# A change to a kernel

A Trainium2 kernel in raw Bass. Each change is traced through the code before it is run; then its result is given, and at the end why.

## The inputs

From the reference program:

~~~python
D_MODEL = 1024
BATCH = 1
SEQ = 256
DEPTH = 2
CHUNK = 64
Q_BLOCK = 128
HEAD_DIM = 64
ATTN_HEADS = D_MODEL // 128
CONV_GROUPS = D_MODEL // 256
HGRN_HEADS = D_MODEL // 256
CONV_WIDTH = 3
ATTN_W = ATTN_HEADS * HEAD_DIM
CONV_C = CONV_GROUPS * HEAD_DIM
HGRN_W = HGRN_HEADS * HEAD_DIM
D_MIX = ATTN_W + CONV_C + HGRN_W
IN_SIZES = (ATTN_W, ATTN_W, ATTN_W, ATTN_HEADS,
            CONV_C, CONV_C, CONV_C,
            HGRN_W, HGRN_W, HGRN_W, HGRN_W)
D_IN = sum(IN_SIZES)
IN_SPLITS = [int(v) for v in np.cumsum(IN_SIZES)[:-1]]
D_FF = (7 * D_MODEL) // 2
N_EXPERTS = 8
TOP_K = 2
N_DENSE = (DEPTH + 1) // 2
N_MOE = DEPTH // 2
EPS = 1e-6
FORGET_BIAS_MEAN = 3.0
MASK_VALUE = -1e30
MASK_LOG_DECAY = -1e4
TINY = 1e-30
GRID_W = 64
A_HEADS = 8
A_KV_HEADS = 2
A_GROUP = A_HEADS // A_KV_HEADS
A_HEAD_DIM = 64
AXIAL_THETA = 10000.0
B_HEADS = 8
B_QK_DIM = 32
B_V_DIM = 2 * B_QK_DIM
B_ROT_DIM = B_QK_DIM // 4
ROPE_THETA = 500000.0
C_HEADS = 8
C_Q_RANK = 384
def setup_inputs(seed=0):
    out = dict(first_inputs(seed))
    for name, value in second_inputs(seed + 1).items():
        if name != "x":
            out[name + "_2"] = value
    return out
def setup_inputs(seed=0):
    import zlib
    import numpy as np
    out = dict(_drawn_inputs(seed))
    spreads = {}
    factors = {'hgrn_lb_logits': 6.948,
     'moe_router_b': 4.407,
     'ln1_g_2': 6.103,
     'a_q_norm_2': 8.0,
     'a_k_norm_2': 8.0,
     'b_lambda_2': 5.302,
     'b_subln_2': 8.0,
     'c_q_norm_2': 8.0,
     'c_kv_norm_2': 8.0,
     'ln2_g_2': 3.248,
     'final_g_2': 2.739}
    for name, (base, spread) in spreads.items():
        noise = np.random.default_rng([zlib.crc32(name.encode()), seed]).standard_normal(out[name].shape)
        drawn = base * np.exp(spread * noise) if base else spread * noise
        out[name] = __import__('jax').numpy.asarray(drawn.astype(out[name].dtype))
    for name, factor in factors.items():
        out[name] = (out[name] * factor).astype(out[name].dtype)
    return out
~~~

## The kernel

This version passes the check below. Parts that the changes do not touch are left out, as marked.

~~~python
import itertools
from contextlib import ExitStack
import numpy as np
import concourse.bass as bass
from concourse import mybir
F32 = mybir.dt.float32
F32R = mybir.dt.float32r
ACT = mybir.ActivationFunctionType
ALU = mybir.AluOpType
AX = mybir.AxisListType.X
P = 128
S = 256
NT = S // P
# ... lines 14 to 28 left out
LEVELS = 8
# ... lines 30 to 33 left out
NE = 8
D_FF2 = 4096
G2 = D_FF2 // UC
NOPE, ROT = 64, 32
QW = NOPE + ROT
MIX1 = 17
MIX2 = 37
U_FIRST = 2 * MIX1 + 3 * G1
# ... lines 42 to 47 stand in the diff
U_SECOND = U_FIRST + U_MOE
U_ALL = U_SECOND + 2 * (MIX2 + 2 * G2)
MOE_ORDER = [0, 1, 2, 3]
for n in range(1, NG):
    MOE_ORDER += [PER_G * n + i for i in range(4)] + [PER_G * (n - 1) + i for i in (4, 5)]
MOE_ORDER += [PER_G * (NG - 1) + i for i in (4, 5)]
# ... lines 54 to 65 left out
    def next(self, k=1):
        self.n += k
        return self.n
# ... lines 69 to 71 left out
    def next(self, sem, k=1):
        return self.of.setdefault(sem.name, Count()).next(k)
# ... lines 74 to 76 left out
    def __init__(self, pair, value, place, dst, keys=S, bias=None, decay=None, less=None):
        self.pair, self.value, self.place, self.dst = pair, value, place, dst
# ... lines 79 to 83 left out
def build(nc, io):
    ctx = ExitStack()
    with ctx:
# ... lines 87 to 92 left out
        hi_ready, lo_ready, unit_used = sem("hi_ready"), sem("lo_ready"), sem("unit_used")
# ... lines 94 to 121 left out
        logits_done, logits_taken, logits_less, logits_exped, rank_ready, gates_ready, slots_done, slots_ready, slots_shifted = (
# ... lines 123 to 130 left out
        places_turned, places_taken, slot_gates_done, slot_gates_taken = (
            sem(n) for n in ("places_turned", "places_taken", "slot_gates_done", "slot_gates_taken"))
        moe_silu, moe_mult, moe_turned, moe_hi, moe_lo, out_hi, out_lo, scattered, expert_added = (
# ... lines 134 to 149 left out
        top = (nc.sbuf_base + 63) // 64 * 64
# ... lines 151 to 157 left out
        class Region:
            def __init__(self, start):
                self.top = start
            def put(self, name, shape, dtype=F32):
                t = at(name, shape, self.top, dtype)
                self.top += rows(shape)
                return t
        base = Region(top)
        raw = [base.put(f"raw{i}", [P, UNIT]) for i in range(RAW)]
        whi = [base.put(f"whi{i}", [P, UNIT], F32R) for i in range(SPLIT)]
# ... lines 168 to 173 stand in the diff
        at_hlo = base.top
        hlo = base.put("hlo", [P, DK, S], F32R)
        v2 = base.put("v2", [P, DEPTH, V2N])
        vx = base.put("vx", [P, 8 + 64 + 8 + 64])
        selT = base.put("selT", [16, DK, P], F32R)
        ident = base.put("ident", [P, P])
        ones = base.put("ones", [P, P])
        epsc = base.put("epsc", [P, 1])
        rs = base.put("rs", [16, S])
        rs_hi = at("rs_hi", [16, S], base.top, F32R)
        rs_lo = at("rs_lo", [16, S], base.top + 4 * S, F32R)
        small = base.put("small", [P, 512])
        qs1 = base.put("qs1", [P, 1])
        selw = base.put("selw", [P, DK, 16])
        stat = base.put("stat", [P, PB, 8])
        overflow = base.put("overflow", [1, 1], mybir.dt.int32)
        rstd = base.put("rstd", [P, S])
# ... lines 191 to 194 left out
        PS = ctx.enter_context(nc.psum_tensor("PS", [P, 8, 512], F32))
        def banks(b, n):
            return PS[:, b:b + n, :].rearrange("p b c -> p (b c)")
        def pair(t, i):
            return t[:, 2 * i:2 * i + 2, :].rearrange("p t s -> p (t s)")
# ... lines 200 to 262 left out
        pm = rm.put("pm", [P, NE, S], F32R)
# ... lines 264 to 268 left out
        places = rm.put("places", [P, NT, NE, P], F32R)
# ... lines 270 to 280 left out
        gates = small[:, 32:48]
        gsl = small[:, 400:408]
# ... lines 283 to 310 left out
        end2 = r.top
        r = Region(at_qk)
        qc = r.put("qc", [P, NH, S])
        kc = r.put("kc", [P, NH, S])
        r = Region(rp.top)
# ... lines 316 to 319 left out
        end2 = max(end2, r.top)
        r = Region(soft)
        rl = [r.put(f"rl{i}", [P, 512]) for i in range(3)]
        bhi = [r.put(f"bhi{i}", [P, 2, S], F32R) for i in range(3)]
        blo = [r.put(f"blo{i}", [P, 2, S], F32R) for i in range(3)]
        fin = ra.top, rh.top, ry.top, rm.top, end2, r.top
# ... lines 326 to 331 stand in the diff
            a, b = V1[name]
            return v1[:, l, a:b]
        def vec2(l, name):
            a, b = V2[name]
            return v2[:, l, a:b]
        def column(v):
# ... lines 338 to 404 left out
        def sync_program(sp):
# ... lines 406 to 415 left out
            for j in range(DK // 2):
                sp.dma_start(xT[:, 2 * j:2 * j + 2, :], io["xT"][:, 2 * j:2 * j + 2, :]).then_inc(x_loaded[j], 16)
# ... lines 418 to 426 left out
            sp.wait_ge(expert_added, 4 * NE)
            flag = sp.value_load(overflow[0:1, 0:1], min_val=0, max_val=1)
            with sp.If(flag > 0):
                for r in range(1, ROUNDS):
                    with sp.Fori(0, NE) as e:
                        for i in range(PER_G * GE):
                            n = (r - 1) * U_MOE + i
                            sp.wait_ge(over_used, e * (PER_G * GE) + (n + 1))
# ... lines 435 to 445 left out
        def scalar_program(act):
            C = Counts()
            stream = Count()
            fillers = []
            def after(sem, k=1):
                act.wait_ge(sem, C.next(sem, k))
            def step(ins):
                ins.then_inc(act_chain, 1)
                act.wait_ge(act_chain, C.next(act_chain))
            def split_hi(s):
                act.wait_ge(raw_landed[s % RAW], 16 * (s // RAW + 1))
                if s >= SPLIT:
                    act.wait_ge(unit_used, s - SPLIT + 1)
                act.activation(whi[s % SPLIT][:], raw[s % RAW][:], ACT.Copy).then_inc(hi_ready, 1)
            def take():
                s = stream.next() - 1
                if s + LEAD < U_ALL:
                    split_hi(s + LEAD)
                return s + 1
            def x_pair(i, j):
                if i == 4:
                    act.wait_ge(expert_added, 4 * (NE - 1) + j + 1)
# ... lines 468 to 471 left out
            def square(j):
                act.activation(hT[:, 2 * j:2 * j + 2, :], xT[:, 2 * j:2 * j + 2, :], ACT.Square).then_inc(squared, 1)
# ... lines 474 to 484 left out
            def root(bank, columns=False):
# ... lines 486 to 489 left out
                act.activation(rstd[:], PS[:, bank, 0:S], ACT.Sqrt, bias=epsc[:], scale=1.0 / D).then_inc(rooted, 1)
            def split_normed():
                for j in range(DK // 2):
                    after(h_scaled)
                    act.activation(hhi[:, 2 * j:2 * j + 2, :], hT[:, 2 * j:2 * j + 2, :], ACT.Copy).then_inc(h_hi, 1)
# ... lines 495 to 505 left out
            def take_out(filled):
                if filled:
                    f, used = filled
# ... lines 509 to 525 left out
            def attention(jobs, pbs, pts, fill_every=1, halves=(), early=None, behind=None):
# ... lines 527 to 529 left out
                for n in range(len(jobs) + 2):
# ... lines 531 to 547 left out
                    if n >= 2 and jobs[n - 2].value:
                        after(mixed)
                        act.activation(jobs[n - 2].dst, PS[:, 6, 0:2 * P].rearrange("p (t q) -> p t q", t=2),
                                       ACT.Copy).then_inc(mixed_out, 1)
                        C.next(mixed_out)
                    if 1 <= n <= len(jobs) and jobs[n - 1].value:
# ... lines 554 to 558 left out
                        act.activation(pts[k % 2][:, :, 0:kb, :], tp[:, :, 0:kb, :], ACT.Copy).then_inc(pt_ready, 1)
# ... lines 560 to 563 left out
            def first_mixer(l):
# ... lines 565 to 584 left out
                act.activation(flat(rk), PS[:, 4, :], ACT.Copy).then_inc(rk_ready, 1)
# ... lines 586 to 595 left out
                act.activation(dq[:], PS[:, 5, 0:NT * NH].rearrange("p (t h) -> p t h", t=NT),
                               ACT.Copy).then_inc(decay_taken, 1)
                act.activation(nd_hi[:], PS[0:NH, 4, 0:S], ACT.Copy, scale=-1.0).then_inc(decay_taken, 1)
# ... lines 599 to 608 left out
                act.activation(aX.rearrange("p (b s) -> p b s", b=2), PS[:, 0:2, 0:2 * P], ACT.Copy).then_inc(cross_taken, 1)
                out_of(6, flat(cb))
                after(hgrn_done)
                act.activation(pair(yT, 3), PS[:, 5, :], ACT.Copy).then_inc(hgrn_taken, 1)
# ... lines 613 to 620 left out
                def split_y(j):
                    act.activation(yhi[:, 2 * j:2 * j + 2, :], yT[:, 2 * j:2 * j + 2, :], ACT.Copy).then_inc(y_hi, 1)
# ... lines 623 to 647 left out
            def out_to_router():
# ... lines 649 to 651 left out
                for j in range(DK // 2):
# ... lines 653 to 656 left out
                    act.activation(xg[:, 2 * j, :], xT[:, 2 * j, :], ACT.Copy, scale=gain(2 * j)).then_inc(gained_act, 1)
            def router():
                after(logits_done)
                act.activation(rs[0:NE, :], PS[0:NE, 0, 0:S], ACT.Copy).then_inc(logits_out, 1)
# ... lines 661 to 665 left out
                ex = small[:, 32:48].rearrange("p (t e) -> p t e", t=NT)
                after(logits_less)
                act.activation(ex, ex, ACT.Exp).then_inc(logits_exped, 1)
                token_rows(1)
            def token_rows(t):
                act.activation(rows_hi_T[:, t, :], banks(4 + 2 * t, 2), ACT.Copy, scale=rcol[:, t:t + 1]).then_inc(rows_hi, 1)
            def cum_exp():
                after(cum_done)
                act.activation(qe[:].rearrange("p g l s -> p (g l s)"), banks(0, 4), ACT.Exp).then_inc(cum_exped, 1)
            def swiglu():
                def up(g):
# ... lines 677 to 684 left out
                    act.activation(ahi[i][:], sil[i][:].rearrange("p (t s) -> p t s", t=2), ACT.Copy).then_inc(ff_hi, 1)
# ... lines 686 to 690 left out
                split_all_x(2)
            def routed(r):
                for i in range(16):
                    es, k, b = slice(4 * (i // DK), 4 * (i // DK) + 4), i % DK, i % 4 * 2
                    after(gathered_hi)
# ... lines 696 to 702 stand in the diff
                    used = take()
                    if n == 1:
                        turn()
                    act.wait_ge(unit_used, used)
                    act.activation(msil[:], PS[:, 2 + 2 * (n % 2), :], ACT.Silu).then_inc(moe_silu, 1)
                    take()
# ... lines 709 to 721 stand in the diff
                    after(moe_turned)
                    act.activation(mahi[:].rearrange("p f s -> p (f s)"), PS[:, 6, :], ACT.Copy).then_inc(moe_hi, 1)
                up(0)
                for n in range(1, NG):
                    up(n)
                    down(n - 1)
                    turn()
                down(NG - 1)
            def over_round(r):
                routed(r)
                act.wait_ge(places_taken, r + 1)
                act.wait_ge(taken_act, 16 * (r + 1))
                with act.Fori(0, NE) as e:
                    act.activation(xshi[:].rearrange("p k s -> p (k s)"),
                                   xghi[:, bass.ds(e, 1), :, :].rearrange("p a k s -> p (a k s)").bitcast(F32),
                                   ACT.Copy).then_inc(over_tokens, 1)
                    act.activation(pms[:], pm[:, bass.ds(e, 1), :].rearrange("p a s -> p (a s)").bitcast(F32),
                                   ACT.Copy).then_inc(over_tokens, 1)
                    for g in range(GE):
                        n = (r - 1) * NG + g
                        act.wait_ge(over_used, e * (PER_G * GE) + (PER_G * n + 2 + 1))
                        act.activation(msil[:], PS[:, 2, :], ACT.Silu).then_inc(over_silu, 1)
                        act.wait_ge(over_turned, e * GE + (n + 1))
                        act.activation(mahi[:].rearrange("p f s -> p (f s)"), PS[:, 6, :], ACT.Copy).then_inc(over_hi, 1)
                    act.wait_ge(over_used, e * (PER_G * GE) + ((r - 1) * U_MOE + PER_G * GE + 1))
                    act.activation(ohi[:], banks(0, 2), ACT.Copy).then_inc(over_out_hi, 1)
                    act.wait_ge(over_added, e * 4 + ((r - 1) * NE * 4 + 4))
            def second_mixer(l):
# ... lines 750 to 765 left out
                act.activation(va[:].rearrange("p t c -> p (t c)"), PS[:, 4, 0:S], ACT.Copy).then_inc(va_ready, 1)
# ... lines 767 to 775 left out
                act.activation(yahi[:], y2[:, 0:4, :], ACT.Copy).then_inc(y_hi, 1)
# ... lines 777 to 781 left out
                act.activation(chi[:], cc[:, 0:5, :], ACT.Copy).then_inc(latent_hi, 1)
                after(rope_done)
                act.activation(kc[NOPE:QW, :, :], cc[NOPE:QW, 5:6, :].to_broadcast([ROT, NH, S]),
                               ACT.Copy).then_inc(kr_ready, 1)
                fill(len(fillers))
                take()
                act.activation(hhi[:, 0:4, :], y2[:, 4:8, :], ACT.Copy).then_inc(y_hi, 1)
                for i in range(2):
                    act.wait_ge(unit_used, take())
# ... lines 791 to 793 left out
                used = take()
                after(keys_done)
                act.activation(kc[0:NOPE, :, :], banks(4, 4).rearrange("p (h s) -> p h s", s=S)[0:NOPE, :, :],
                               ACT.Copy).then_inc(drained, 1)
                act.wait_ge(unit_used, used)
                act.activation(vc[:].rearrange("p t c -> p (t c)"), banks(0, 2), ACT.Copy).then_inc(drained, 1)
# ... lines 800 to 802 left out
                def latent_hi_of(c):
                    act.wait_ge(mixed_out, C.now(mixed_out))
                    act.activation(hhi[:, 4 + 2 * c:6 + 2 * c, :], y2[:, 8 + 2 * c:10 + 2 * c, :],
                                   ACT.Copy).then_inc(y_hi, 1)
# ... lines 807 to 817 left out
            def relu_ffn(l):
                def up(g):
# ... lines 820 to 824 left out
                    act.activation(bhi[i][:], rl[i][:].rearrange("p (t s) -> p t s", t=2), ACT.Copy).then_inc(ff_hi, 1)
# ... lines 826 to 853 left out
            with act.If(flag > 0):
                act.wait_ge(expert_added, 4 * NE)
# ... lines 856 to 862 left out
        def vector_program(dve):
            C = Counts()
            stream = Count()
            fillers = []
            def after(sem, k=1):
                dve.wait_ge(sem, C.next(sem, k))
            def step(ins):
                ins.then_inc(dve_chain, 1)
                dve.wait_ge(dve_chain, C.next(dve_chain))
            def split_lo(s):
                dve.wait_ge(hi_ready, s + 1)
                dve.tensor_tensor(wlo[s % SPLIT][:], raw[s % RAW][:], whi[s % SPLIT][:].bitcast(F32),
                                  ALU.subtract).then_inc(lo_ready, 1)
            def take():
                s = stream.next() - 1
                if s + LEAD < U_ALL:
                    split_lo(s + LEAD)
                return s + 1
            def split_x(i, j):
                gain = norm_gain(i)
                hi, lo, taken, done = (hhi, hlo, h_hi, h_ready) if i % 2 else (uhi[i // 4], ulo[i // 4], u_hi, u_ready)
# ... lines 884 to 986 left out
            def attention(jobs, pbs, fill_every=1, halves=(), early=None, behind=None):
# ... lines 988 to 990 left out
                for n in range(len(jobs) + 2):
# ... lines 992 to 1011 left out
                    if n < len(halves) and halves[n][2] == 0:
                        used = take()
# ... lines 1014 to 1069 left out
            def first_mixer(l):
# ... lines 1071 to 1073 left out
                used = take()
# ... lines 1075 to 1114 left out
                dve.scalar_tensor_tensor(out=nd_lo[:], in0=PS[0:NH, 4, 0:S], scalar=-1.0, in1=nd_hi[:].bitcast(F32),
                                         op0=ALU.mult, op1=ALU.subtract).then_inc(decay_rest, 1)
# ... lines 1117 to 1141 left out
                def split_y(j):
                    ts = slice(2 * j, 2 * j + 2)
                    after(y_hi)
                    dve.tensor_tensor(ylo[:, ts, :], yT[:, ts, :], yhi[:, ts, :].bitcast(F32),
                                      ALU.subtract).then_inc(y_split, 1)
# ... lines 1147 to 1162 left out
            def add_to_x(j):
                out = pair(xT, j)
                dve.tensor_tensor(out, out, PS[:, j, :], ALU.add).then_inc(x_added, 1)
            def out_to_x(i):
                take()
                used = take()
                for j in range(DK // 2):
                    if j % 2:
                        dve.wait_ge(unit_used, used + j // 2)
# ... lines 1172 to 1180 left out
            def sums_to_x(i):
                used = take()
                for j in range(DK // 2 + 1):
                    if j < DK // 2 - 1:
                        after(bank_done)
                    if j == DK // 2 - 1:
                        dve.wait_ge(unit_used, used)
# ... lines 1188 to 1195 left out
            def swiglu():
                def up(g):
                    i = g % 2
                    used = take()
                    if g == 0:
                        inverse()
                    dve.wait_ge(unit_used, used)
                    scaled(4 + 2 * i, sil[i][:]).then_inc(gate_scaled, 1)
                    used = take()
                    after(silu_done)
                    step(dve.tensor_tensor(by_token(sil[i][:]), by_token(sil[i][:]), over_tiles(rstd[:], NT), ALU.mult))
                    dve.wait_ge(unit_used, used)
                    dve.tensor_tensor(sil[i][:], sil[i][:], PS[:, 5 + 2 * i, :], ALU.mult).then_inc(act_mult, 1)
                    after(ff_hi)
                    dve.tensor_tensor(alo[i][:], sil[i][:].rearrange("p (t s) -> p t s", t=2),
                                      ahi[i][:].bitcast(F32), ALU.subtract).then_inc(ff_ready, 1)
# ... lines 1212 to 1216 left out
            def out_to_router():
                gain = norm_gain(3)
                take()
                used = take()
                for j in range(DK // 2):
                    if j % 2:
                        dve.wait_ge(unit_used, used + j // 2)
# ... lines 1224 to 1233 left out
            def token_rows(t):
                after(rows_hi)
                dve.scalar_tensor_tensor(out=rows_lo_T[:, t, :], in0=banks(4 + 2 * t, 2), scalar=rcol[:, t:t + 1],
                                         in1=rows_hi_T[:, t, :].bitcast(F32), op0=ALU.mult,
                                         op1=ALU.subtract).then_inc(rows_ready, 1)
# ... lines 1239 to 1241 left out
            ex = small[:, 32:48].rearrange("p (t e) -> p t e", t=NT)
# ... lines 1243 to 1245 left out
            def router():
# ... lines 1247 to 1257 left out
                dve.tensor_tensor(ex, lg, m.unsqueeze(2).to_broadcast([P, NT, NE]), ALU.subtract).then_inc(logits_less, 1)
                mine = lg.unsqueeze(3).to_broadcast([P, NT, NE, NE])
                other = lg.unsqueeze(2).to_broadcast([P, NT, NE, NE])
                earlier = vx[:, 80:144].rearrange("p (e j) -> p e j", e=NE).unsqueeze(1).to_broadcast([P, NT, NE, NE])
                dve.tensor_tensor(gt, other, mine, ALU.is_gt)
                step(dve.tensor_tensor(eq, other, mine, ALU.is_equal))
                step(dve.tensor_tensor(eq, eq, earlier, ALU.mult))
                step(dve.tensor_tensor(gt, gt, eq, ALU.add))
                step(dve.tensor_reduce(rank, gt, AX, ALU.add))
# ... lines 1267 to 1271 left out
                dve.tensor_tensor(slots.rearrange("p (t e) -> p t e", t=NT), cnt, rank, ALU.mult).then_inc(slots_shifted, 1)
                after(slots_shifted)
            def gating():
                dve.tensor_scalar(overflow[:], most, float(P), None, ALU.is_gt).then_inc(flag_ready, 1)
                after(logits_exped)
# ... lines 1277 to 1283 stand in the diff
                    dve.tensor_scalar(sl, slots, float(-P * r), None, ALU.add).then_inc(slots_shifted, 1)
                    after(slots_shifted)
                def place(es):
                    shape = [P, NT, NE // 2, P]
                    slot_of = sl.rearrange("p (t e) -> p t e", t=NT)[:, :, es]
                    dve.tensor_tensor(places[:, :, es, :], iota[:].unsqueeze(1).unsqueeze(1).to_broadcast(shape),
                                      slot_of.unsqueeze(3).to_broadcast(shape), ALU.is_equal).then_inc(places_ready, 1)
                place(slice(0, 4))
# ... lines 1292 to 1296 left out
                for i in range(16):
                    es, k, b = slice(4 * (i // DK), 4 * (i // DK) + 4), i % DK, i % 4 * 2 + 1
                    if i == 4:
                        place(slice(4, 8))
                    if i == 6 and r == 0:
                        gating()
                    after(gathered)
                    dve.tensor_copy(xglo[:, es, k, :], PS[:, b, :].rearrange("p (e s) -> p e s",
                                                                             e=4)).then_inc(taken_dve, 1)
# ... lines 1306 to 1316 stand in the diff
                    for i in range(4):
                        if n == 1 and i == 2:
                            turn()
                        if n % GE == 2 and n > GE and 1 <= i <= 2:
                            expert_to_x(e - 1, 1 + i)
                        if n or i < 3:
                            used = take()
                    after(moe_silu)
                    dve.wait_ge(unit_used, used + (n == 0))
                    dve.scalar_tensor_tensor(out=mact[:], in0=msil[:], scalar=gsl[:, e:e + 1],
                                             in1=PS[:, 3 + 2 * (n % 2), :], op0=ALU.mult,
                                             op1=ALU.mult).then_inc(moe_mult, 1)
                    if n == 0:
# ... lines 1330 to 1336 stand in the diff
                            after(out_hi)
                            dve.tensor_tensor(olo[:, cs], PS[:, c, :], ohi[:, cs].bitcast(F32),
                                              ALU.subtract).then_inc(out_lo, 1)
                    elif n % GE == GE - 1:
                        after(out_hi)
                        dve.tensor_tensor(olo[:], banks(0, 2), ohi[:].bitcast(F32), ALU.subtract).then_inc(out_lo, 1)
                def turn():
                    after(moe_hi)
                    dve.tensor_tensor(malo[:].rearrange("p f s -> p (f s)"), PS[:, 6, :],
                                      mahi[:].rearrange("p f s -> p (f s)").bitcast(F32),
                                      ALU.subtract).then_inc(moe_lo, 1)
                up(0)
                for n in range(1, NG):
                    up(n)
                    if n % GE == 1 and n > 1:
                        expert_to_x(n // GE - 1, 0)
                        expert_to_x(n // GE - 1, 1)
                    down(n - 1)
# ... lines 1355 to 1361 stand in the diff
                if r == 1:
                    dve.tensor_copy(small[0:1, 440:441], small[0:1, 384:385]).then_inc(over_used, 1)
                with dve.Fori(0, NE) as e:
                    dve.tensor_copy(gs1[:], gsl[:, bass.ds(e, 1)])
                    dve.tensor_copy(xslo[:].rearrange("p k s -> p (k s)"), xglo[:, bass.ds(e, 1), :, :].rearrange(
                        "p a k s -> p (a k s)").bitcast(F32)).then_inc(over_tokens, 1)
                    dve.wait_ge(over_tokens, e * 3 + ((r - 1) * NE * 3 + 3))
                    for g in range(GE):
                        n = (r - 1) * NG + g
                        dve.wait_ge(over_silu, e * GE + (n + 1))
                        dve.wait_ge(over_used, e * (PER_G * GE) + (PER_G * n + 4 + 1))
                        dve.scalar_tensor_tensor(out=mact[:], in0=msil[:], scalar=gs1[:], in1=PS[:, 3, :], op0=ALU.mult,
                                                 op1=ALU.mult).then_inc(over_mult, 1)
                        dve.wait_ge(over_hi, e * GE + (n + 1))
                        dve.tensor_tensor(malo[:].rearrange("p f s -> p (f s)"), PS[:, 6, :],
                                          mahi[:].rearrange("p f s -> p (f s)").bitcast(F32),
                                          ALU.subtract).then_inc(over_lo, 1)
                    dve.wait_ge(over_out_hi, e + ((r - 1) * NE + 1))
                    dve.tensor_tensor(olo[:], banks(0, 2), ohi[:].bitcast(F32), ALU.subtract).then_inc(over_out_lo, 1)
                    for q in range(4):
                        dve.wait_ge(over_scattered, e * 4 + ((r - 1) * NE * 4 + q + 1))
                        dve.tensor_tensor(pair(xT, q), pair(xT, q), PS[:, 2 + q, :], ALU.add).then_inc(over_added, 1)
                    dve.wait_ge(over_added, e * 4 + ((r - 1) * NE * 4 + 4))
            def split_y(lo, y, hi):
                after(y_hi)
                dve.tensor_tensor(lo, y, hi.bitcast(F32), ALU.subtract).then_inc(y_split, 1)
            def second_mixer(l):
                used = take()
                inverse()
                dve.wait_ge(unit_used, used)
                scaled(4, pair(qa, 0)).then_inc(rows_taken, 1)
                normed(4 + 2 * l, True)
                used = take()
                dve.wait_ge(unit_used, used)
                scaled(5, pair(qa, 1)).then_inc(rows_taken, 1)
# ... lines 1397 to 1401 left out
                dve.tensor_reduce(nlam[:, 0:2], pr, AX, ALU.add).then_inc(lam_dotted, 1)
# ... lines 1403 to 1424 left out
                dve.tensor_tensor(clo[:], cc[:, 0:5, :], chi[:].bitcast(F32), ALU.subtract).then_inc(latent_ready, 1)
                rope_c(cc[NOPE:QW, 5:6, :], cc[NOPE:QW, 5:6, :], cc[QW:P, 5:6, :], y2[NOPE:QW, 8:9, :], 1.0)
                fill(len(fillers))
                used = take()
                dve.wait_ge(unit_used, used)
                for i in range(2):
                    gate(0, 0, i, 6 + i)
                for i in range(2):
                    dve.wait_ge(unit_used, take())
# ... lines 1434 to 1439 left out
                used = take()
                dve.wait_ge(unit_used, used)
# ... lines 1442 to 1447 left out
                for jj in range(2):
                    used = take()
                    dve.wait_ge(unit_used, used)
                    for i in range(2):
                        gate(2, jj, i, 4 + 2 * jj + i)
                    for i in range(2):
                        after(merged_hi)
                        ts = slice(4 * jj + 2 * i, 4 * jj + 2 * i + 2)
                        dve.scalar_tensor_tensor(out=mlo[:, ts, :], in0=mg[:, ts, :], scalar=0.5,
                                                 in1=mhi[:, ts, :].bitcast(F32), op0=ALU.mult,
                                                 op1=ALU.subtract).then_inc(merged_ready, 1)
                take()
                out_to_x(5 + 2 * l)
            def relu_ffn(l):
                def up(g):
                    i = g % 3
                    used = take()
                    if g == 0:
                        inverse()
                    dve.wait_ge(unit_used, used)
# ... lines 1468 to 1472 left out
                    dve.tensor_tensor(blo[i][:], rl[i][:].rearrange("p (t s) -> p t s", t=2),
                                      bhi[i][:].bitcast(F32), ALU.subtract).then_inc(ff_ready, 1)
# ... lines 1475 to 1495 left out
            experts()
            with dve.If(flag > 0):
                dve.wait_ge(expert_added, 4 * NE)
                for r in range(1, ROUNDS):
                    over_round(r)
# ... lines 1501 to 1506 stand in the diff
            normed(8, False)
        def tensor_program(pe):
            C = Counts()
            stream = Count()
            fillers = []
            emptied = [None] * 8
            coming = {}
            def after(sem, k=1):
                pe.wait_ge(sem, C.next(sem, k))
            def empty(b, n, sem):
                emptied[b:b + n] = [(sem, C.next(sem))] * n
            def claim(b, n=1):
                for sem, value in dict.fromkeys(x for x in emptied[b:b + n] if x):
                    pe.wait_ge(sem, value)
                emptied[b:b + n] = [None] * n
            def mm(out, a, b, start, stop):
                return pe.matmul(out, a, b, start=start, stop=stop, skip_group_check=True)
# ... lines 1524 to 1527 left out
            def take():
                s = stream.next() - 1
                pe.wait_ge(lo_ready, s + 1)
                return whi[s % SPLIT], wlo[s % SPLIT]
# ... lines 1532 to 1541 left out
            def unit_T(bank, hi, lo, first=False):
# ... lines 1543 to 1552 left out
                ins.then_inc(unit_used, 1)
            def unit_tok(bank, hi, lo, first=False):
# ... lines 1555 to 1564 left out
                ins.then_inc(unit_used, 1)
# ... lines 1566 to 1568 left out
            def project(unit, bank, first=False):
                unit(bank, hhi, hlo, first)
                empty(bank, 1, drained)
# ... lines 1572 to 1639 left out
            def branch_unit(bank, hi, lo, rounds=(range(4),)):
# ... lines 1641 to 1645 left out
                ins.then_inc(unit_used, 1)
# ... lines 1647 to 1747 left out
            def levels(t, vs):
                for v in vs:
# ... lines 1750 to 1753 left out
                    for h in range(4):
                        lo, g = HD * (h % 2), h // 2
                        own = v == LEVELS - 1
# ... lines 1757 to 1831 left out
            def out_half(k0, c, hi, lo, first):
# ... lines 1833 to 1849 left out
                ins.then_inc(unit_used, 1)
            def down(a_hi, a_lo, first, last):
# ... lines 1852 to 1865 left out
                ins.then_inc(unit_used, 1)
# ... lines 1867 to 1888 left out
            def router():
# ... lines 1890 to 1929 left out
                for t in range(NT):
                    ins = mm(PS[0:1, 1, 32:32 + NE], ones[:, 0:1], rank[:, t, :], t == 0, t == NT - 1)
# ... lines 1932 to 1934 left out
            def routed(r):
                for n in range(0, 16, 2):
                    if n % DK == 0:
                        after(places_ready)
                    for j, src in enumerate((rows_hi_T, rows_lo_T)):
                        if n == 0 and j == 1:
                            pe.wait_ge(rows_ready, NT)
                        for i in (n, n + 1):
                            es, k, b = slice(4 * (i // DK), 4 * (i // DK) + 4), i % DK, i % 4 * 2 + j
                            claim(b)
                            for t in range(NT):
                                ins = mm(PS[:, b, :], src[:, t, k * P:(k + 1) * P], places[:, t, es, :],
# ... lines 1947 to 1965 stand in the diff
                    out = PS[:, bank, f * S:(f + 1) * S]
# ... lines 1967 to 1976 stand in the diff
                return ins
            def experts():
                def up(n):
                    e = n // GE
                    for i in range(4):
# ... lines 1982 to 1984 left out
                        if n % GE == 2 and n > GE and 1 <= i <= 2:
                            expert_to_x(e - 1, 1 + i)
                        w_hi, w_lo = take()
                        if i % 2 == 0:
                            claim(b)
                        for k in range(4):
                            kk, cs = 4 * (i % 2) + k, slice(k * GF, (k + 1) * GF)
                            ins = mm3(PS[:, b, :], xghi[:, e, kk, :], xglo[:, e, kk, :], w_hi[:, cs], w_lo[:, cs],
                                      kk == 0, kk == DK - 1)
                        ins.then_inc(unit_used, 1)
                    empty(2 + 2 * (n % 2), 1, moe_silu)
                    empty(3 + 2 * (n % 2), 1, moe_mult)
                def down(n):
                    for i in range(2):
# ... lines 1999 to 2012 left out
                        ins.then_inc(unit_used, 1)
                    if n % GE == GE - 1:
                        empty(0, 2, out_lo)
                def turn(n):
                    claim(6)
                    pe.wait_ge(moe_mult, n + 1)
                    turned_rows().then_inc(moe_turned, 1)
                    emptied[6] = (moe_lo, n + 1)
                up(0)
                for n in range(1, NG):
                    up(n)
                    if n % GE == 1 and n > 1:
                        pe.wait_ge(out_lo, C.now(out_lo))
                        expert_to_x(n // GE - 1, 0)
                        expert_to_x(n // GE - 1, 1)
                    down(n - 1)
                    turn(n)
                down(NG - 1)
                pe.wait_ge(out_lo, C.now(out_lo))
# ... lines 2032 to 2038 stand in the diff
                    pe.wait_ge(over_tokens, e * 3 + ((r - 1) * NE * 3 + 3))
                    for g in range(GE):
                        n = (r - 1) * NG + g
                        for i in range(PER_G):
                            pe.wait_ge(over_landed, e * (16 * PER_G * GE) + 16 * (PER_G * n + i + 1))
                            if i == 4:
                                pe.wait_ge(over_mult, e * GE + (n + 1))
                                turned_rows().then_inc(over_turned, 1)
                                pe.wait_ge(over_lo, e * GE + (n + 1))
                            for k in range(4):
                                if i < 4:
                                    kk, cs = 4 * (i % 2) + k, slice(k * GF, (k + 1) * GF)
                                    out, x_hi, x_lo = PS[:, 2 + i // 2, :], xshi[:, kk, :], xslo[:, kk, :]
                                    first, last = kk == 0, kk == DK - 1
                                else:
                                    ff, c = 2 * (i - 4) + k // 2, k % 2
                                    cs = slice(k // 2 * D + c * 512, k // 2 * D + (c + 1) * 512)
# ... lines 2056 to 2061 left out
                    for q in range(4):
                        scatter(q, 2 + q, pms[:]).then_inc(over_scattered, 1)
                    pe.wait_ge(over_added, e * 4 + ((r - 1) * NE * 4 + 4))
            def second_mixer(l):
# ... lines 2066 to 2101 left out
                for i in range(2):
# ... lines 2103 to 2111 left out
                    ins.then_inc(unit_used, 1)
# ... lines 2113 to 2130 left out
                ins.then_inc(unit_used, 1)
# ... lines 2132 to 2158 left out
            with pe.If(flag > 0):
                pe.wait_ge(expert_added, 4 * NE)
# ... lines 2161 to 2313 left out
~~~

## The check

Each version is built for the chip and then run in the instruction-level simulator with its race detector on. The run must end, and the outputs must be finite and agree with the reference within bounds. A version can fail by a data race, a semaphore race, a deadlock, NaN or inf, wrong values, a read of memory that it has not written, or a refusal by the build. The simulator fills memory that was never written with NaN and refuses most reads of bytes that still belong to an earlier tile. The race detector takes semaphore waits and drains, with what follows from them, as order. Queue order serves between TensorE's matmuls and transposes, except in the row-tile case below; on another engine it does not order a compute instruction's write after an earlier compute instruction's read, whatever the distance. It also counts as data races, when nothing orders them, two engines on one PSUM bank and 32-partition quadrant, reads included; two matmuls from different row tiles of one tiling mode into one bank and quadrant; and two Pool instructions in which different Q7 cores both read or both write the same 16 partitions, the cores being counted from each operand's start partition. A wait on an engine's compute instruction covers its earlier compute instructions. Most reads of SBUF or PSUM bytes last written under another tensor's name are refused, padding included.

## Change 1, to the kernel above

~~~diff
--- before.py
+++ after.py
@@ -42,6 +42,8 @@
 ROUNDS = S // P
 GF = 512
 GE = D_FF // GF
+TG = P + 2 * NE
+TURNED = [0, 1, 4, 5, 6, 7]
 NG = NE * GE
 PER_G = 6
 U_MOE = PER_G * NG
@@ -168,6 +170,10 @@
         wlo = [base.put(f"wlo{i}", [P, UNIT], F32R) for i in range(SPLIT)]
         xT = base.put("xT", [P, DK, S])
         slow_raw = at("slow_raw", [P, UNIT], base.top)
+        rt = Region(base.top)
+        idg = rt.put("idg", [P, NT, TG], F32R)
+        gall = rt.put("gall", [P, NT, NE * (2 * NE + 2)])
+        gsum = rt.put("gsum", [P, NE, 2])
         hT = base.put("hT", [P, DK, S])
         at_hhi = base.top
         hhi = base.put("hhi", [P, DK, S], F32R)
@@ -326,6 +332,10 @@
         assert max(fin) <= nc.sbuf_usable_end, (fin, nc.sbuf_usable_end)
         def by_token(x):
             return x.rearrange("p (t s) -> p t s", s=S)
+        def turned_groups():
+            for t in range(NT):
+                for g in range(3):
+                    yield t, TURNED[3 * t + g], slice(3 * g, min(3 * g + 3, NE))
         def over_tiles(x, n):
             return x.unsqueeze(1).to_broadcast([P, n, S])
         def vec1(l, name):
@@ -696,7 +706,11 @@
                     act.activation(xghi[:, es, k, :], PS[:, b, :].rearrange("p (e s) -> p e s", e=4),
                                    ACT.Copy).then_inc(taken_act, 1)
                 after(places_turned)
-                act.activation(pm[:].rearrange("p e s -> p (e s)"), banks(0, 4), ACT.Copy).then_inc(places_taken, 1)
+                for t, b, es in turned_groups():
+                    n = es.stop - es.start
+                    ins = act.activation(pm[:, es, t * P:(t + 1) * P],
+                                         PS[:, b, 0:n * TG].rearrange("p (e c) -> p e c", c=TG)[:, :, 0:P], ACT.Copy)
+                ins.then_inc(places_taken, 1)
             def experts():
                 def up(n):
                     take()
@@ -709,13 +723,15 @@
                     take()
                 def down(n):
                     take()
-                    used = take()
                     if n == NG - 1:
                         after(half_out)
                         act.activation(ohi[:, 0:512], PS[:, 0, :], ACT.Copy).then_inc(out_hi, 1)
-                        act.wait_ge(unit_used, used)
+                        act.wait_ge(unit_used, stream.n + 1)
                         act.activation(ohi[:, 512:], PS[:, 1, :], ACT.Copy).then_inc(out_hi, 1)
-                    elif n % GE == GE - 1:
+                        take()
+                        return
+                    used = take()
+                    if n % GE == GE - 1:
                         act.wait_ge(unit_used, used)
                         act.activation(ohi[:], banks(0, 2), ACT.Copy).then_inc(out_hi, 1)
                 def turn():
@@ -1277,7 +1293,12 @@
                 step(dve.tensor_tensor(ex, ex, rank, ALU.mult))
                 step(dve.tensor_reduce(m, ex, AX, ALU.add))
                 step(dve.reciprocal(m, m))
-                dve.tensor_tensor(ex, ex, m.unsqueeze(2).to_broadcast([P, NT, NE]), ALU.mult).then_inc(gates_ready, 1)
+                step(dve.tensor_tensor(ex, ex, m.unsqueeze(2).to_broadcast([P, NT, NE]), ALU.mult))
+                halves = idg[:, :, P:TG].rearrange("p t (e h) -> p t e h", h=2)
+                step(dve.tensor_copy(halves[:, :, :, 0], ex))
+                dve.tensor_copy(idg[:, :, 0:P], ident[:].unsqueeze(1).to_broadcast([P, NT, P]))
+                dve.tensor_tensor(halves[:, :, :, 1], ex, halves[:, :, :, 0].bitcast(F32),
+                                  ALU.subtract).then_inc(gates_ready, 1)
             def routed(r):
                 sl = small[:, 416:432] if r else slots
                 if r:
@@ -1306,11 +1327,20 @@
                 if r == 0:
                     take()
                 after(places_turned)
-                dve.tensor_copy(gsl, PS[:, 4, 0:NE]).then_inc(slot_gates_taken, 1)
+                after(places_taken)
+                for t, b, es in turned_groups():
+                    n = es.stop - es.start
+                    mine = gall[:, t, es.start * 2 * NE:es.stop * 2 * NE].rearrange("p (e c) -> p e c", c=2 * NE)
+                    ins = dve.tensor_copy(mine, PS[:, b, 0:n * TG].rearrange("p (e c) -> p e c", c=TG)[:, :, P:TG])
+                step(ins)
+                own = [gall[:, t, :].rearrange("p (e c) -> p e c", c=2 * NE + 2)[:, :, 0:2] for t in range(NT)]
+                step(dve.tensor_tensor(gsum[:], own[0], own[1], ALU.add))
+                dve.tensor_tensor(gsl, gsum[:, :, 0], gsum[:, :, 1], ALU.add).then_inc(slot_gates_taken, 1)
                 after(slot_gates_taken)
-            def expert_to_x(e, q):
+            def expert_to_x(e, q, bank=None):
                 after(scattered)
-                dve.tensor_tensor(pair(xT, q), pair(xT, q), PS[:, 6 + q % 2, :], ALU.add).then_inc(expert_added, 1)
+                dve.tensor_tensor(pair(xT, q), pair(xT, q), PS[:, bank or 6 + q % 2, :],
+                                  ALU.add).then_inc(expert_added, 1)
             def experts():
                 def up(n):
                     e = n // GE
@@ -1330,7 +1360,8 @@
                         take()
                 def down(n):
                     take()
-                    take()
+                    if n < NG - 1:
+                        take()
                     if n == NG - 1:
                         for c in range(2):
                             cs = slice(c * 512, (c + 1) * 512)
@@ -1355,7 +1386,7 @@
                     turn()
                 down(NG - 1)
                 for q in range(4):
-                    expert_to_x(NE - 1, q)
+                    expert_to_x(NE - 1, q, (6, 7, 2, 3)[q])
             def over_round(r):
                 routed(r)
                 dve.wait_ge(taken_dve, 16 * (r + 1))
@@ -1501,6 +1532,7 @@
             for l in range(DEPTH):
                 if l == 0:
                     split_all_x(4)
+                    take()
                 second_mixer(l)
                 relu_ffn(l)
             inverse()
@@ -1947,19 +1979,17 @@
                                          t == 0, t == NT - 1)
                             ins.then_inc(gathered if j else gathered_hi, 1)
                             empty(b, 1, taken_dve if j else taken_act)
-                claim(0, 5)
                 if r == 0:
                     after(gates_ready)
-                for e in range(NE):
-                    for t in range(NT):
-                        pe.transpose(banks(0, 4)[:, e * S + t * P:e * S + (t + 1) * P], places[:, t, e, :].bitcast(F32),
-                                     ident[:])
-                    for t in range(NT):
-                        ins = mm(PS[:, 4, e:e + 1], places[:, t, e, :].bitcast(F32),
-                                 gates[:, t * NE + e:t * NE + e + 1], t == 0, t == NT - 1)
+                for t, b, es in turned_groups():
+                    claim(b)
+                    for e in range(es.start, es.stop):
+                        c = (e - es.start) * TG
+                        ins = mm(PS[:, b, c:c + TG], places[:, t, e, :], idg[:, t, :], True, True)
                 ins.then_inc(places_turned, 1)
-                empty(0, 4, places_taken)
-                empty(4, 1, slot_gates_taken)
+                taken = C.next(slot_gates_taken)
+                for b in TURNED:
+                    emptied[b] = (slot_gates_taken, taken)
             def scatter(q, bank, at_places):
                 for f in range(2):
                     cs = slice((2 * q + f) * P, (2 * q + f + 1) * P)
@@ -1967,10 +1997,11 @@
                     mm(out, ohi[:, cs], at_places, True, False)
                     ins = mm(out, olo[:, cs], at_places, False, True)
                 return ins
-            def expert_to_x(e, q):
-                claim(6 + q % 2)
-                scatter(q, 6 + q % 2, pm[:, e, :]).then_inc(scattered, 1)
-                empty(6 + q % 2, 1, expert_added)
+            def expert_to_x(e, q, bank=None):
+                bank = bank or 6 + q % 2
+                claim(bank)
+                scatter(q, bank, pm[:, e, :]).then_inc(scattered, 1)
+                empty(bank, 1, expert_added)
             def turned_rows():
                 for f in range(GF // P):
                     ins = pe.transpose(PS[:, 6, f * P:(f + 1) * P], mact[:, f * P:(f + 1) * P], ident[:])
@@ -2032,7 +2063,7 @@
                 for q in range(4):
                     if q == 2:
                         pe.wait_ge(out_lo, C.next(out_lo))
-                    expert_to_x(NE - 1, q)
+                    expert_to_x(NE - 1, q, (6, 7, 2, 3)[q])
             def over_round(r):
                 routed(r)
                 with pe.Fori(0, NE) as e:
~~~

### Trace

1. Hunks in order.
 - New constants `TG = 144` and `TURNED = [0,1,4,5,6,7]`.
 - New tensors `idg`, `gall`, `gsum`, laid from the `base.top` where `hT` and `slow_raw` also start.
 - New generator `turned_groups`.
 - ACT `routed`: `pm` is filled by six copies instead of one; one `places_taken` increment.
 - ACT last `down`: its second `take()` moves behind the `ohi` copies.
 - DVE `gating`: builds `idg` before `gates_ready`.
 - DVE `routed`: waits `places_taken`, fills `gall`, `gsum`, `gsl`.
 - DVE and PE `expert_to_x`: optional bank; the last expert uses 6, 7, 2, 3.
 - DVE last `down`: one `take()` less, with one more after `split_all_x(4)`.
 - PE `routed`: transposes and gate matmuls become matmuls against `idg` in six banks, freed by `slot_gates_taken`.

2. Groups. For t=0: (bank 0, experts 0:3), (1, 3:6), (4, 6:8). For t=1: banks 5, 6, 7 likewise. A full bank holds 3·144 = 432 fp32 columns of 512, so no matmul crosses a bank. `slice(6, min(9, 8))` gives n=2, 288 columns. Each matmul is start=True, stop=True with one write per column. The Trainium skill's PSUM page says `first_mm` clears bits and not data, so a later group in the bank leaves earlier results intact.

3. Does the matmul give the transpose? The stationary operand is `places[:, t, e, :]`, tokens by slots, and the moving one is `idg[:, t, :]`. out[slot, j] = places[j, slot] for j<128, which is what `pe.transpose` gave. Columns 128..143 give each expert's gate, hi and lo, for the slot's token. Both operands are F32R, as in the gather. One operand is 0/1, and the hi/lo pair keeps the gate's precision.

4. Indices of `gall`. Expert e writes 16e..16e+15 in row t; its own pair is at 16e+2e+h = 18e+h. The read view uses blocks of 18 and takes 0:2, so 18e+h matches. The largest index read is 127; written indices are 0..127, and 128..143 lie outside the selected elements. Adding t=0 and t=1 and then hi and lo is right, since a slot holds a token from only one t.

5. `gating` order. `step` completes ex before halves 0; halves 0 is stepped before it is read back. The `ident` copy has no increment, but the following subtract carries `gates_ready`, and a wait on it covers earlier DVE work. The bytes 0:128 and both halves are all written. PE runs `after(gates_ready)` before the first `idg` read. On r=1 no new `gates_ready` is made, and none is waited for.

6. Space and overlap. `idg` is 2·144·4 = 1152 bytes, `gall` 2·8·18·4 = 1152, `gsum` 64: 2368 bytes inside `hT`'s 8·256·4 = 8192. Is `hT` still needed at `gating`? DVE reaches it after `gathered` counts, which follow `rows_ready`, which follow `rcol`; the norm's reading of `hT` precedes `rcol`. The next `square` into `hT` is behind `expert_added` in `x_pair(4)`, hence after the DVE's reads of `gsum` and the PE's reads of `idg`. `square` rewrites whole pairs before any read. Whether a left-out tensor overlays `hT` during `experts` is not visible.

7. `slow_raw` in the overflow round. Only r=1 exists, since `ROUNDS = S // P` is 2. Sync's first load waits `over_used` 1, printed on the DVE after `routed(r)`. That `routed` waited `places_turned` (PE finished with `idg`) and `slot_gates_taken` (finished with `gall` and `gsum`). The load therefore cannot overwrite `idg` early.

8. PSUM hand-over. The last gather uses i=12..15 leave `taken_act` on even banks and `taken_dve` on odd ones. `claim(b)` now waits on each of the six as it is reached. ACT reads after `places_turned`; DVE reads the same banks after `places_turned` and then `places_taken`. So ACT and DVE never read one bank together. All six banks then wait for `slot_gates_taken`, which follows `places_taken`. Banks 2 and 3 keep their gather entries, and `claim(b)` in `up(0)` meets them.

9. Did the old `places_taken` entry on banks 0..3 also guard `pm` for the scatter? It did; now `up(1)` claims banks 4 and 5 through `slot_gates_taken`, and DVE made that only after `places_taken`. The scatter's reads of `pm` are ordered. `gsl` is read on DVE after `after(slot_gates_taken)`. In the overflow round the `pms` copy has ACT's own `places_taken` wait of 2, reached by one increment per round.

10. Last expert's banks. GE = 3584/512 = 7, NG = 56. n=55 is odd and uses 4 and 5; banks 2 and 3 last served n=54, with entries `moe_silu` and `moe_mult`. `claim(2)` and `claim(3)` wait on those. Bank 6 carries `moe_lo` 56. No entry of the bank tuple is zero, so `bank or` is sound, and DVE and PE use the same tuple. `expert_added` still counts in order q=0..3.

11. ACT's moved `take`. After the first take `stream.n` is s, and the wait is s+1, the value `used` had. PE's last down unit needs only its own lo, made LEAD units earlier, so delaying `split_hi` holds up nothing it needs.

12. DVE's moved `take`. The total is unchanged: one less at n=55, one more when l==0. Nothing printed between them calls `take` or uses `stream.n`. `split_lo` of unit U_SECOND−1+LEAD now follows `split_all_x(4)`. The PE work between (scatter, overflow, sums) takes no unit, and the second mixer's first unit has an earlier lo. Could Sync be stuck on that lo before its overflow branch, while DVE waits inside `over_round`? It would need Sync to issue, ahead of `sp.wait_ge(expert_added, 4 * NE)`, a load that waits on this lo. Lines 418 to 426 are left out, so this stays an open risk, confined to the overflow path.

13. Does tracing `routed(1)` inside the `If` leave waits that fail when it is skipped? The gather already left `taken_act`/`taken_dve` entries on banks 5 to 7 from that branch, so its close, left out, must already deal with such entries; the new entries sit in the same list. DVE's extra `places_taken` count has no later printed use.

14. Legality: each DVE instruction reads at most one PSUM operand; `gsum` adds use SBUF at partition 0; ACT and DVE access patterns have at most three free dimensions.

15. Forecast. No printed line yields a failure. The riskiest new access is `idg` over `hT` and `slow_raw`, closed by `over_used` after `places_turned` and by `expert_added` before `square`. The residual doubt is the delayed DVE `take` against left-out Sync lines. A pass is expected.

Verdict before the run: it passes the check (chance of passing: 80 in 100).

### Result

The version deadlocked.

~~~text
DeadlockException: Deadlock detected!
simulate(): machine quiescent with 14 timeline(s) still parked — deadlock:
  Core 0: DVE waits for an instruction of its own.
  The program has branches, so an instruction said to be still to come may never run.
  Core 0: DVE is stuck at I-7021 (EventSemaphore, just before kernel.py:907): dve_chain (Sem118) is 92 and must be >= 94. DVE I-7022 (TensorTensor, kernel.py:907) would add 1, but comes 1 instruction after this wait, on the same engine; 86 more instructions would add to it.
  Core 0: PL is stuck at I-26483 (EventSemaphore): barrier_Pool_Activation_PE_DVE_SP_gather (Sem96) is 0 and must be >= 4. SP I-26480 (Drain, just after kernel.py:454) would add 1, but comes 138 instructions after I-1420, where SP is stuck; 3 more instructions would add to it.
  Core 0: PE is stuck at 
~~~

## Trying a fix

The message, cut at PE, has DVE waiting for `dve_chain` 94 with the count at 92; DVE itself is the only engine said to add to it, and its next addition lies behind the wait. `step` takes its target from the count `C` kept while the code is traced. Change 1 put two `step` calls, `step(ins)` and the `gsum` sum, into `routed`. `over_round(1)` traces `routed(1)` inside `dve.If(flag > 0)`, so `C` gains 2 there even when the branch is skipped: 92 + 2 = 94. Step 13 looked at `emptied` and `places_taken` only. A repair can give order without touching a count used after the branch. Lowering `C` would weaken later waits when the branch runs. `slots_shifted` already serves DVE self-waits in `routed`, and has no printed later use.

~~~diff
--- before.py
+++ after.py
@@ -1333,7 +1333,9 @@
                     mine = gall[:, t, es.start * 2 * NE:es.stop * 2 * NE].rearrange("p (e c) -> p e c", c=2 * NE)
                     ins = dve.tensor_copy(mine, PS[:, b, 0:n * TG].rearrange("p (e c) -> p e c", c=TG)[:, :, P:TG])
-                step(ins)
+                ins.then_inc(slots_shifted, 1)
+                after(slots_shifted)
                 own = [gall[:, t, :].rearrange("p (e c) -> p e c", c=2 * NE + 2)[:, :, 0:2] for t in range(NT)]
-                step(dve.tensor_tensor(gsum[:], own[0], own[1], ALU.add))
+                dve.tensor_tensor(gsum[:], own[0], own[1], ALU.add).then_inc(slots_shifted, 1)
+                after(slots_shifted)
                 dve.tensor_tensor(gsl, gsum[:, :, 0], gsum[:, :, 1], ALU.add).then_inc(slot_gates_taken, 1)
                 after(slot_gates_taken)
~~~

Both dependent pairs, `gall` to `gsum` and `gsum` to `gsl`, keep a completed self-wait, while `dve_chain` is no longer advanced inside the branch, so its traced and real counts agree whether or not the branch runs. The new risk is a left-out wait on `slots_shifted` by another engine or after the branch; the printed uses are all DVE self-waits before or inside it. A fault behind the deadlock, such as the moved `take`, could still show. A pass is likely. Chance of passing: 84 in 100.

The patched version passed the check.

The run confirms that `dve_chain` no longer falls short and that no second fault shows in the check; the patched version was not run on a chip. The patch cures the fault and keeps both completed waits and all of change 1. In the failed run the shortfall of exactly two, the number of `step` calls added to `routed`, shows that the overflow branch was skipped. For the patched run no message shows whether it ran, so the pass is not evidence for the path on which it does. That `slots_shifted` has no other use which the two further increments would disturb rests in part on lines left out.

## Why change 1 failed

A wait built after a runtime branch may count only as many increments as are made whichever path runs. The rule follows from `step`, whose target is counted in Python while the program is built, and from `with dve.If(flag > 0):` around `over_round(r)`. Before change 1, the printed waits of DVE `routed` for r=1 were on semaphores such as `slots_shifted`, which no printed DVE code after the branch waits on.

A chip would hang too: the wait cannot be met, and the Trainium skill's page on debugging hangs lists unsatisfiable semaphore waits as a cause.

The trace in hindsight. Step 13 asked the right question, whether waits built inside the `If` fail when it is skipped, but tested only PE's bank entries and `places_taken`. Step 4 checked the arithmetic of the `gall` and `gsum` lines and passed over their waits. Step 15's statement that no printed line yields a failure was therefore false: the two `step` calls, the definition of `step` and the `If` are all printed.

The printed `dve.wait_ge(dve_chain, C.next(dve_chain))` shows one running count shared by the whole DVE program. The old r=1 lines, `.then_inc(slots_shifted, 1)` followed by `after(slots_shifted)`, already avoided `step` there. The new `step` calls in `gating` are safe, since it is called only with `r == 0`.

Step 12's open risk, the delayed DVE `take` on the overflow path, is not the reported fault. The patched version keeps that `take`; whether its overflow path was exercised is not shown.

To carry over. When a change adds a counted wait to code that is also built inside a runtime branch, check every semaphore whose build-time count it advances, helpers such as `step` included. If the same count is waited on after the branch, skipping the branch leaves those waits short.
